# A change to a kernel

A Trainium2 kernel in raw Bass. Each change is traced through the code before it is run; then its result is given, and at the end why.

## The inputs

From the reference program:

~~~python
D_MODEL = 1024
BATCH = 1
SEQ = 256
DEPTH = 1
RET_HEADS = 4
RET_QK_DIM = 128
RET_V_DIM = 256
RET_CHUNK = 128
ROPE_BASE = 10000.0
MOBA_HEADS = 8
MOBA_HEAD_DIM = 128
MOBA_BLOCK = 256
MOBA_TOPK = 3
MOBA_Q_CHUNK = 16
D_FF = 2816
CONV_WIDTH = 3
NORM_EPS = 1e-6
RET_QK = RET_HEADS * RET_QK_DIM
RET_V = RET_HEADS * RET_V_DIM
MOBA_W = MOBA_HEADS * MOBA_HEAD_DIM
IN_SPLITS = (RET_QK, RET_QK, RET_V, RET_V, MOBA_W, MOBA_W, MOBA_W)
D_IN = RET_QK * 2 + RET_V * 2 + MOBA_W * 3
kernel_name = "hybrid_retention_moba_convffn"
_drawn_inputs = setup_inputs
def setup_inputs(seed: int = 0) -> dict:
    key = jax.random.key(seed)
    ks = jax.random.split(key, 18)
    f32 = jnp.float32
    def nrm(k, shape, fan_in):
        return jax.random.normal(k, shape, f32) * (fan_in ** -0.5)
    def gain(k, shape):
        return 1.0 + 0.02 * jax.random.normal(k, shape, f32)
    def small(k, shape):
        return 0.02 * jax.random.normal(k, shape, f32)
    L = DEPTH
    return {
        "x": jax.random.normal(ks[0], (BATCH, SEQ, D_MODEL), f32),
        "attn_norm": gain(ks[1], (L, D_MODEL)),
        "w_in": nrm(ks[2], (L, D_MODEL, D_IN), D_MODEL),
        "ret_norm_gain": gain(ks[3], (L, RET_V)),
        "ret_norm_bias": small(ks[4], (L, RET_V)),
        "moba_q_gain": gain(ks[5], (L, MOBA_HEAD_DIM)),
        "moba_k_gain": gain(ks[6], (L, MOBA_HEAD_DIM)),
        "w_ret_o": nrm(ks[7], (L, RET_V, D_MODEL), RET_V),
        "w_moba_o": nrm(ks[8], (L, MOBA_W, D_MODEL), MOBA_W),
        "w_gate": nrm(ks[9], (L, D_MODEL, 2 * D_MODEL), D_MODEL),
        "b_gate": small(ks[10], (L, 2 * D_MODEL)),
        "w_out": nrm(ks[11], (L, D_MODEL, D_MODEL), D_MODEL),
        "ffn_norm": gain(ks[12], (L, D_MODEL)),
        "w_up": nrm(ks[13], (L, D_MODEL, 2 * D_FF), D_MODEL),
        "conv_w": nrm(ks[14], (L, CONV_WIDTH, 2 * D_FF), CONV_WIDTH),
        "conv_b": small(ks[15], (L, 2 * D_FF)),
        "w_down": nrm(ks[16], (L, D_FF, D_MODEL), D_FF),
    }
def setup_inputs(seed=0):
    import zlib
    import numpy as np
    out = dict(_drawn_inputs(seed))
    spreads = {}
    factors = {'attn_norm': 3.532,
     'ret_norm_gain': 8.0,
     'ret_norm_bias': 8.0,
     'moba_q_gain': 8.0,
     'moba_k_gain': 8.0,
     'b_gate': 8.0,
     'ffn_norm': 12.365,
     'conv_b': 12.013}
    for name, (base, spread) in spreads.items():
        noise = np.random.default_rng([zlib.crc32(name.encode()), seed]).standard_normal(out[name].shape)
        drawn = base * np.exp(spread * noise) if base else spread * noise
        out[name] = __import__('jax').numpy.asarray(drawn.astype(out[name].dtype))
    for name, factor in factors.items():
        out[name] = (out[name] * factor).astype(out[name].dtype)
    return out
~~~

## The kernel

This version passes the check below. Parts that the changes do not touch are left out, as marked.

~~~python
import math
import numpy as np
import concourse.bass as bass
from concourse import mybir
from contextlib import ExitStack
P = 128
SEQ, D = 256, 1024
NT = SEQ // P
KT = D // P
RET_HEADS, RET_QK, RET_V = 4, 128, 256
MOBA_HEADS, HEAD = 8, 128
D_FF = 2816
# ... lines 13 to 15 left out
SLOTS = 4
# ... lines 17 to 23 left out
QK_SCALE = 1.0 / math.sqrt(HEAD)
MASKED = -3.0e38
(V_R0, V_R1, Q_R, K_R, G_R0, G_R1, Q_M0, Q_M1, K_M0, K_M1, V_M0, V_M1,
 GATE_R0, GATE_R1, RET_O0, RET_O1, GATE_M0, GATE_M1, MOBA_O0, MOBA_O1,
 OUT0, OUT1, UP0) = range(23)
TOKEN_BLOCKS = (V_R0, V_R1, Q_M0, Q_M1, K_M0, K_M1, V_M0, V_M1, OUT0, OUT1, UP0)
DOWN_FIRST_HALF = 2 * (UP0 + UP_BLOCKS)
OUT_PIECES = ((0, 0, 512), (0, 512, 1024), (1, 0, 512), (1, 512, 768), (1, 768, 1024))
HALVES = DOWN_FIRST_HALF + DOWN_HALVES
# ... lines 33 to 39 stand in the diff
    return UNITS[name][0] + j
COL_Q_GAIN, COL_K_GAIN, COL_RET_GAIN, COL_RET_BIAS, COL_GATE_BIAS, COL_CONV = 0, 1, 2, 10, 18, 34
CONV_COLS = 16 * UP_BLOCKS
COLS = COL_CONV + CONV_COLS
def hybrid_layer(nc, x, x_chan0, x_chan1, x_chan2, x_chan3, weights, gain_row_in, cols, ident_in, mask_in, rotary_in, decay_in, out):
    f32 = mybir.dt.float32
    f32r = mybir.dt.float32r
    u16 = mybir.dt.uint16
    ALU = mybir.AluOpType
# ... lines 49 to 51 left out
    with ExitStack() as ctx:
        def sb(name, shape, dt=f32):
            return ctx.enter_context(nc.sbuf_tensor(name, shape, dt))
        def sem(name):
            return ctx.enter_context(nc.semaphore(name))
        raw = [sb(f"w_raw{r}", [P, HALF_ELEMS]) for r in range(SLOTS)]
        inv_x = sb("inv_x", [P, 2])
        h_hi = sb("h_hi", [P, KT, SEQ], f32r)
        h_lo = sb("h_lo", [P, KT, SEQ], f32r)
        a_hi = sb("a_hi", [P, D_FF // P, SEQ], f32r)
        a_lo = sb("a_lo", [P, D_FF // P, SEQ], f32r)
# ... lines 63 to 79 left out
        area = sb("area", [P, 8192])
        x_head = sb("xs", [P, 2 * KT + 2048])
        w_pair = [w_pair0, w_pair1, w_pair2, w_pair3]
        xs, gain_col = x_head[:, 2 * KT:], x_head[:, 0:KT]
        ys = sb("ys", [P, 2048])
# ... lines 85 to 87 left out
        cos_t = area[:, 0:256]
        sin_t = area[:, 256:512]
        rotary = area[:, 0:512]
        decay = area[:, 512:2048]
        ret_t = area[:, 0:2048].rearrange("p (k s) -> p k s", k=KT)
        gates = area[:, 0:2048].rearrange("p (k s) -> p k s", k=KT)
        qr_t = area[:, 2048:3072].rearrange("p (h s) -> p h s", h=RET_HEADS)
        kr_t = area[:, 3072:4096].rearrange("p (h s) -> p h s", h=RET_HEADS)
        v_r = [part[:, KT:2 * KT, :].rearrange("p (t h) d -> p t h d", t=NT) for part in (a_hi, a_lo)]
        ret_p = [part[:, 0:6, :].rearrange("p k s -> p (k s)").rearrange("p (h s) -> p h s", h=RET_HEADS)
                 for part in (a_hi, a_lo)]
        qm_t = area[:, 2048:4096].rearrange("p (h s) -> p h s", h=MOBA_HEADS)
        km_t = area[:, 4096:6144].rearrange("p (h s) -> p h s", h=MOBA_HEADS)
        g_t = area[:, 6144:8192].rearrange("p (k s) -> p k s", k=KT)
        v_m = area[:, 6144:8192].rearrange("p (t d) -> p t d", t=NT)
        probs_t = area[:, 2048:5120].rearrange("p (h s) -> p h s", h=MOBA_HEADS)
        gain_row = area[:, 5120:6144]
        PAD = 2
        u_in = area[:, 0:2 * 4 * (PAD + SEQ)].rearrange("p (b m s) -> p b m s", b=2, m=4)
        conv = area[:, 2064:2064 + 2048].rearrange("p (b m s) -> p b m s", b=2, m=4)
        xg_hi, xg_lo = a_hi[:, 0:KT, :], a_lo[:, 0:KT, :]
        square_out = a_hi[:, 2 * KT:2 * KT + 4, :].rearrange("p k s -> p (k s)")
        square_out2 = a_lo[:, 2 * KT:2 * KT + 4, :].rearrange("p k s -> p (k s)")
        discard = a_hi[:, 2 * KT:2 * KT + 4, :].rearrange("p k (i c) -> p (k i) c", c=P)
        prod = area[:, 6144:7168].rearrange("p (b m s) -> p b m s", b=2, m=2)
        x_tok = xs[:, :].rearrange("p (t d) -> p t d", t=NT)
        x_t = xs[:, :].rearrange("p (k s) -> p k s", k=KT)
        hn_t = area[:, 2048:4096].rearrange("p (k s) -> p k s", k=KT)
        y_tok = ys[:, :].rearrange("p (t d) -> p t d", t=NT)
        qn = xs[:, :].rearrange("p (b t d) -> p b t d", b=2, t=NT)
        ret_probs = xs[:, 0:1536].rearrange("p (h s) -> p h s", h=4)
# ... lines 119 to 124 stand in the diff
                  for part in (area[:, 5120:6144], ys[:, 1024:2048])]
        bank = [ctx.enter_context(nc.psum_tensor(f"bank{i}", [P, 512], f32)) for i in range(8)]
        raw_loaded = [sem(f"raw_loaded{r}") for r in range(SLOTS)]
        head_loaded = {(n, q): raw_loaded[n] if q == cuts[-2] else sem(f"head_loaded{n}{q}")
                       for n, cuts in enumerate(HEAD_CUTS) for q in cuts[:-1]}
        x_chan_loaded = [sem(f"x_chan_loaded{c}") for c in range(len(X_PIECES))]
        xg_hi_ready = sem("xg_hi_ready")
        xg_lo_ready = sem("xg_lo_ready")
# ... lines 133 to 140 left out
        unit_made = sem("unit_made")
        unit_read = [sem(f"unit_read{k}") for k in range(4)]
# ... lines 143 to 157 left out
        gn_stats_ready = sem("gn_stats_ready")
        gn_rstd_ready = sem("gn_rstd_ready")
        sums_qk = sem("sums_qk")
        inv_qk_ready = sem("inv_qk_ready")
        ret_affine = sem("ret_affine")
        ret_gated = sem("ret_gated")
        ret_hi_ready = sem("ret_hi_ready")
        ret_split = sem("ret_split")
# ... lines 166 to 171 stand in the diff
        merged_split = sem("merged_split")
        out_summed = sem("out_summed")
        sums_x2 = sem("sums_x2")
        inv_x2_ready = sem("inv_x2_ready")
        xn2_ready = sem("xn2_ready")
        up_summed = sem("up_summed")
        h2_hi_ready = sem("h2_hi_ready")
        pads_ready = sem("pads_ready")
# ... lines 180 to 196 left out
        def ubank(u):
            return bank[4 + u % 4]
        def wait_unit_read(eng, u):
            eng.wait_ge(unit_read[u % 4], u // 4 + 1)
# ... lines 201 to 206 left out
        def w_parts(n, r=None):
            r = n % SLOTS if r is None else r
# ... lines 209 to 216 left out
        def _(sp):
            def load_quarters(n, q0):
                q1 = q0 + HEAD_CUTS[n][1]
                part = weights[n, 32 * q0:32 * q1, :].rearrange("g (s c) -> (g s) c", c=512 * (q1 - q0))
                sp.dma_start(raw[n][:, 512 * q0:512 * q1], part).then_inc(head_loaded[n, q0], 16)
            def load_x_chan(c, piece):
                k0, k1 = X_PIECES[c]
                a, z = 2 * KT + SEQ * k0 if k0 else 0, 2 * KT + SEQ * k1
                sp.dma_start(x_head[:, a:z], piece).then_inc(x_chan_loaded[c], 16)
# ... lines 226 to 236 left out
            for q in (0, 2):
                for n in (2, 3):
                    load_quarters(n, q)
                if q == 0:
                    for t in range(NT):
                        sp.dma_start(y_tok[:, t, :], x_view[:, t, :]).then_inc(x_loaded[t], 16)
            sp.dma_start(ident[:, :], ident_in).then_inc(ident_loaded, 16)
            for r in range(SLOTS):
                sp.wait_ge(lo_ready, r + 1)
                sp.dma_start(raw[r][:, :], weights[SLOTS + r]).then_inc(raw_loaded[r], 16)
                if r == 0:
                    sp.dma_start(rotary, rotary_in).then_inc(rotary_loaded, 16)
                if r == SLOTS - 1:
                    sp.dma_start(decay, decay_in).then_inc(tables_loaded, 16)
                    sp.dma_start(mask[:, :], mask_in).then_inc(tables_loaded, 16)
                    sp.dma_start(col[:, :], cols).then_inc(tables_loaded, 16)
            def turn_queries(q, t):
# ... lines 254 to 268 stand in the diff
            for n in range(SLOTS * (ROUNDS + 1), HALVES):
                sp.wait_ge(lo_ready, n - SLOTS + 1)
                sp.dma_start(raw[n % SLOTS][:, :], weights[n]).then_inc(raw_loaded[n % SLOTS], 16)
            for q, (t, c0, c1) in enumerate(OUT_PIECES):
                sp.wait_ge(out_ready, q + 1)
                sp.dma_start(out_view[:, t, c0:c1], y_tok[:, t, c0:c1]).then_inc(stored, 16)
            sp.wait_ge(stored, 16 * len(OUT_PIECES))
        @block.gpsimd
        def _(pool):
# ... lines 278 to 285 left out
            def split_words(q):
                for t in range(NT):
                    wait_bank_read(pool, Q_M0 + q, t)
                    if q:
                        pool.wait_ge(unit_made, unit("ret_t1", 1) + 1)
                    nc.gpsimd.tensor_copy(planes[q][:, t], qn[:, q, t].bitcast(u16).rearrange("p (c w) -> p w c", w=2))\
                        .then_inc(planes_ready, 1)
            nc.gpsimd.memset(w_parts(SLOTS - 1)[1][:, 0:P].bitcast(f32), 0.0).then_inc(zeros_ready, 1)
# ... lines 294 to 297 left out
            pool.wait_ge(gn_stats_ready, 1)
            inv_sqrt(gn_rstd[:, :], gn_mv[:, :, 1], 1.0, 8).then_inc(gn_rstd_ready, 1)
            for q in range(4):
                pool.wait_ge(sums_qk, 2 * (q + 1))
                inv_sqrt(inv_qk[:, q, :], ss_qk[:, q, :], 1.0 / HEAD, 8).then_inc(inv_qk_ready, 1)
                if q == 0:
                    split_words(0)
                    pool.wait_ge(tables_loaded, 48)
                    nc.gpsimd.tensor_tensor(col[:, COL_K_GAIN:COL_K_GAIN + 1], col[:, COL_K_GAIN:COL_K_GAIN + 1],
# ... lines 307 to 313 stand in the diff
                pool.wait_ge(sums_x2, 2 * t + 1)
                step(nc.gpsimd.tensor_scalar(inv_x2[:, t:t + 1], ss_x2[:, 2 * t:2 * t + 1], 1.0 / D, EPS,
                                             ALU.mult, ALU.add))
                pool.wait_ge(sums_x2, 2 * t + 2)
                step(nc.gpsimd.tensor_scalar(inv_x2[:, t:t + 1], ss_x2[:, 2 * t + 1:2 * t + 2], 1.0 / D,
                                             inv_x2[:, t:t + 1], ALU.mult, ALU.add))
                nc.gpsimd.tensor_tensor(inv_x2[:, t:t + 1], inv_x2[:, t:t + 1], neg_half[:, 0:1], ALU.pow)\
                    .then_inc(inv_x2_ready, 1)
        @block.tensor
        def _(pe):
# ... lines 324 to 327 left out
            def start_unit(name, j):
                u = unit(name, j)
                if u >= 4:
                    wait_unit_read(pe, u - 4)
                return ubank(u)
            def token_half(out_banks, n, tiles, first, last):
                hi, lo = (w.rearrange("p (k c) -> p k c", k=4) for w in w_parts(n))
                for kk, t in [(kk, t) for kk in range(4) for t in range(NT)]:
                    k = tiles[kk]
                    s_hi, s_lo = (part[:, k, P * t:P * t + P] for part in (h_hi, h_lo))
# ... lines 338 to 342 left out
            def value_products(k):
                for b in (V_R0, V_R1):
# ... lines 345 to 359 left out
                    for t in range(NT):
                        ins = mm(value_bank(b, t), xg_hi[:, k, P * t:P * t + P], lo, start=False, stop=(k == KT - 1))
# ... lines 362 to 371 left out
            def channel_half(banks, n, slot, r_hi, r_lo, h):
                hi, lo = (w.rearrange("p (k c) -> p k c", k=4) for w in w_parts(n, slot))
                for m in range(4):
                    o = banks[m // 2][:, SEQ * (m % 2):SEQ * (m % 2) + SEQ]
                    for kk in range(4):
# ... lines 377 to 380 left out
                        ins = mm(o, s_lo, r_hi[:, k, :], start=False, stop=(k == KT - 1 and m % 2 == 1))
                return ins
            def channel_block(b, r_hi, r_lo, between=None):
                for h in range(2):
                    n = 2 * b + h
                    pe.wait_ge(lo_ready, n + 1)
                    if b == G_R0:
                        pe.wait_ge(h_ready, h + 1)
                    if h == 0:
                        wait_bank_free(b)
                    channel_half([block_bank(b, 0), block_bank(b, 1)], n, n % SLOTS, r_hi, r_lo, h)\
                        .then_inc(half_used, 1)
                    if h == 0 and between:
                        between()
            def transposes(name, j, pieces):
                o = start_unit(name, j)
                for c, piece in enumerate(pieces):
                    ins = nc.tensor.transpose(o[:, P * c:P * c + P], piece, ident[:, :])
                ins.then_inc(unit_made, 1)
# ... lines 400 to 404 left out
            zeros = w_parts(SLOTS - 1)[1][:, 0:P]
# ... lines 406 to 411 left out
            def inv_rows():
# ... lines 413 to 418 left out
                ins.then_inc(unit_made, 1)
            def tail_ret_scores():
                for h in range(RET_HEADS):
# ... lines 422 to 426 left out
                    mm(o[:, SEQ:SEQ + P], kr_t[:, h, P:SEQ], qr_t[:, h, P:SEQ], start=False, stop=True)\
                        .then_inc(unit_made, 1)
# ... lines 429 to 433 left out
            def tail_ret_out():
                wait_bank_read(pe, V_R0, 1)
                wait_bank_read(pe, V_R1, 1)
                for h in range(RET_HEADS):
                    pe.wait_ge(ret_p_split, h + 1)
                    o = start_unit("ret_out", h)
                    v0, v1 = ([part[:, t, h, :] for part in v_r] for t in range(NT))
                    p0, p1, p2 = ([part[:, h, P * c:P * c + P] for part in ret_p] for c in range(3))
                    split_product(o[:, 0:RET_V], p0, v0, True, False)
                    split_product(o[:, RET_V:2 * RET_V], p1, v0, False, False)
                    split_product(o[:, RET_V:2 * RET_V], p2, v1, False, True).then_inc(unit_made, 1)
            def tail_ret_transpose(g):
                for j in range(2):
                    i = 2 * g + j
                    wait_unit_read(pe, unit("ret_out", i))
                    transposes(f"ret_t{g}", j,
                               [y_tok[:, t, P * k:P * k + P] for k in (2 * i, 2 * i + 1) for t in range(NT)])
            def tail_scores(g):
                for j in range(4):
                    h = 4 * g + j
                    if j == 0:
                        pe.wait_ge(queries_joined, 2 * g + 2)
                        wait_unit_read(pe, unit(f"k_m{g}", 1))
                    o = start_unit(f"scores{g}", j)
# ... lines 458 to 468 stand in the diff
                for j in range(2):
# ... lines 470 to 476 stand in the diff
                                 start=False, stop=(i == 1))
                    ins.then_inc(unit_made, 1)
            for k in range(KT):
                value_products(k)
                if k == 6:
                    inv_rows()
            channel_block(Q_R, xg_hi, xg_lo)
            channel_block(K_R, xg_hi, xg_lo)
            channel_block(G_R0, h_hi, h_lo)
            tail_ret_scores()
            channel_block(G_R1, h_hi, h_lo)
# ... lines 488 to 491 left out
            token_block(K_M0)
            tail_ret_transpose(1)
            token_block(K_M1)
            head_transposes("k_m0", K_M0, qn[:, 0])
            token_block(V_M0)
            head_transposes("k_m1", K_M1, qn[:, 1])
            token_block(V_M1)
            tail_scores(0)
# ... lines 500 to 511 stand in the diff
            channel_block(MOBA_O1, a_hi[:, KT:2 * KT], a_lo[:, KT:2 * KT])
            def one_tile(o, n, t, kh, first, last, after=None):
                hi, lo = (w.rearrange("p (k c) -> p k c", k=4) for w in w_parts(n))
                for kk in range(4):
                    k = 4 * kh + kk
                    s_hi, s_lo = (part[:, k, P * t:P * t + P] for part in (h_hi, h_lo))
                    mm(o, s_hi, hi[:, kk, :], start=(first and kk == 0), stop=False)
                    mm(o, s_hi, lo[:, kk, :], start=False, stop=False)
# ... lines 520 to 530 left out
            for t in range(NT):
                for q in range(4):
# ... lines 533 to 541 left out
                    elif t == 1:
# ... lines 543 to 545 left out
            for t in range(NT):
                wait_bank_read(pe, OUT0, t)
                o = block_bank(UP0, t)
                for h in range(2):
                    n = 2 * UP0 + h
                    pe.wait_ge(lo_ready, n + 1)
                    wait_unit_read(pe, unit(f"h2_t{t}", h))
# ... lines 553 to 556 left out
                    elif t == 1:
                        ins.then_inc(half_used, 1)
            def up_half(b, n, free, slot, jj, h):
# ... lines 560 to 562 left out
                channel_half([bank[2 * jj], bank[2 * jj + 1]], n, slot, h_hi, h_lo, h).then_inc(half_used, 1)
# ... lines 564 to 568 left out
            with pe.Fori(1, UP_BLOCKS // 2) as i:
# ... lines 570 to 574 left out
            for j in range(DOWN_HALVES):
# ... lines 576 to 580 left out
                if last:
                    for t, first, end in OUT_PIECES:
# ... lines 583 to 588 left out
                        for kk in range(2):
                            s_hi, s_lo = (a[:, 2 * j + kk, P * t:P * t + P] for a in (a_hi, a_lo))
# ... lines 591 to 595 left out
                for kk, t in [(kk, t) for kk in range(2) for t in range(NT)]:
                    k = 2 * j + kk
                    s_hi, s_lo = (a[:, k, P * t:P * t + P] for a in (a_hi, a_lo))
# ... lines 599 to 606 left out
        def _(act):
            A = nc.scalar.activation
            nc.scalar.preload_act_table(ACT.Square)
            def split(n, r=None, count=None):
                r = n % SLOTS if r is None else r
                act.wait_ge(raw_loaded[r], 16 * (n // SLOTS + 1) if count is None else count)
                if not isinstance(n, int) or n >= SLOTS:
                    act.wait_ge(half_used, n - (SLOTS - 1))
                A(w_parts(n, r)[0], raw[r][:, :], ACT.Copy).then_inc(hi_ready, 1)
            def split_quarter(n, q):
# ... lines 617 to 619 left out
                A(w_parts(n)[0][:, c], raw[n][:, c], ACT.Copy).then_inc(piece_hi, 1)
            def xg_high(k):
                A(xg_hi[:, k, :], x_t[:, k, :], ACT.Identity, scale=gain_col[:, k:k + 1]).then_inc(xg_hi_ready, 1)
            for c, (k0, k1) in enumerate(X_PIECES):
                act.wait_ge(x_chan_loaded[c], 16)
                for k in range(k0, k1):
# ... lines 626 to 628 left out
                    if k == 5:
                        for t, scratch in enumerate((square_out, square_out2)):
                            act.wait_ge(x_loaded[t], 16)
                            A(scratch, y_tok[:, t, :], ACT.Square, accum_out=ss_x[:, t:t + 1]).then_inc(sums_x[t], 1)
            def copy_block(b, dst):
                for t in range(NT):
                    act.wait_ge(half_used, 2 * b + 2)
                    A(dst(t), block_bank(b, t)[:, :], ACT.Copy).then_inc(bank_read[b % 2], 1)
            def ret_values_high(b):
                for t in range(NT):
# ... lines 639 to 641 left out
                    A(v_r[0][:, t, h:h + 2, :], value_bank(b, t).rearrange("p (h d) -> p h d", h=2), ACT.Identity,
                      scale=inv_x[:, t:t + 1]).then_inc(v_hi_ready, 1)
            def ret_probs_high():
                for h in range(RET_HEADS):
                    wait_unit_read(act, unit("ret_scores", h))
                    A(ret_p[0][:, h, :], ret_probs[:, h, :], ACT.Copy).then_inc(ret_p_hi_ready, 1)
            def h_high():
                for kh in range(2):
# ... lines 650 to 652 left out
                    else:
                        wait_unit_read(act, unit("inv_row", 0))
                    A(h_hi[:, k, :], hn_t[:, k, :], ACT.Copy).then_inc(h_hi_ready, 1)
            def keys_read(g):
                act.wait_ge(gains_ready, 1)
                act.wait_ge(queries_joined, 2)
                for t in range(NT):
                    u = unit(f"k_m{g}", t)
                    act.wait_ge(unit_made, u + 1)
                    A(km_t[:, 4 * g:4 * g + 4, P * t:P * t + P], ubank(u)[:, :].rearrange("p (h s) -> p h s", h=4),
                      ACT.Identity, scale=col[:, COL_K_GAIN:COL_K_GAIN + 1]).then_inc(unit_read[u % 4], 1)
            def silu_gates(b):
                act.wait_ge(half_used, 2 * b + 2)
                for j in range(2):
                    k = 4 * (b - G_R0) + 2 * j
                    A(g_t[:, k:k + 2, :], block_bank(b, j)[:, :].rearrange("p (m s) -> p m s", m=2), ACT.Silu)\
                        .then_inc(bank_read[b % 2], 1)
            def square_heads(b):
# ... lines 671 to 673 left out
                for t in range(NT):
                    for h in range(4):
                        ins = A(discard[:, 4 * t + h, :], block_bank(b, t)[:, HEAD * h:HEAD * h + HEAD], ACT.Square,
                                accum_out=ss_qk[:, b - Q_M0, 4 * t + h:4 * t + h + 1])
                    ins.then_inc(sums_qk, 1)
            def sigmoid_gates(b, first, bias):
                act.wait_ge(half_used, 2 * b + 2)
                for j in range(2):
                    if first == GATE_M0:
                        wait_bank_read(act, RET_O1, 1)
                    for i in range(2):
                        k = 4 * (b - first) + 2 * j + i
                        c = COL_GATE_BIAS + bias + k
                        ins = A(gates[:, k, :], block_bank(b, j)[:, SEQ * i:SEQ * i + SEQ], ACT.Sigmoid,
                                bias=col[:, c:c + 1])
                    ins.then_inc(bank_read[b % 2], 1)
            def ret_read(g):
                for j in range(2):
                    u = unit(f"ret_t{g}", j)
                    act.wait_ge(unit_made, u + 1)
                    for i in range(2):
                        k = 4 * g + 2 * j + i
                        ins = A(ret_t[:, k, :], ubank(u)[:, SEQ * i:SEQ * i + SEQ], ACT.Identity,
                                scale=col[:, COL_RET_GAIN + k:COL_RET_GAIN + k + 1],
                                bias=col[:, COL_RET_BIAS + k:COL_RET_BIAS + k + 1])
                    ins.then_inc(unit_read[u % 4], 1)
                for j in range(2 * g, 2 * g + 2):
                    act.wait_ge(ret_gated, j + 1)
                    A(a_hi[:, 2 * j:2 * j + 2, :], ret_t[:, 2 * j:2 * j + 2, :], ACT.Copy).then_inc(ret_hi_ready, 1)
            def exps(g):
                act.wait_ge(neg_max_ready, g + 1)
                for j in range(4):
                    for c, (lo_c, hi_c) in enumerate(((0, P), (P, P + SEQ))):
                        i = 8 * g + 2 * j + c
# ... lines 708 to 718 stand in the diff
                    k = KT + 4 * g + 2 * j
                    act.wait_ge(unit_made, u + 1)
                    A(a_hi[:, k:k + 2, :], ubank(u)[:, :].rearrange("p (m s) -> p m s", m=2), ACT.Copy)\
                        .then_inc(attn_hi_ready, 1)
            def merged_high(b):
                for j in range(2):
                    i = 2 * (b - MOBA_O0) + j
                    act.wait_ge(merged_ready, i + 1)
                    A(h_hi[:, 2 * i:2 * i + 2, :], merged[:, 2 * i:2 * i + 2, :], ACT.Copy).then_inc(merged_hi_ready, 1)
            def square_x2(t, c):
                wait_bank_read(act, OUT0 + c, t)
                A(y_tok[:, t, 512 * c:512 * c + 512], x_tok[:, t, 512 * c:512 * c + 512], ACT.Square,
                  accum_out=ss_x2[:, 2 * t + c:2 * t + c + 1]).then_inc(sums_x2, 1)
            def h2_high(t):
                for kh in range(2):
                    u = unit(f"h2_t{t}", kh)
                    act.wait_ge(unit_made, u + 1)
                    A(h_hi[:, 4 * kh:4 * kh + 4, P * t:P * t + P],
                      ubank(u)[:, :].rearrange("p (k s) -> p k s", k=4), ACT.Copy).then_inc(h2_hi_ready, 1)
            def up_tok_read(t):
# ... lines 739 to 742 left out
                A(y_tok[:, t, 0:512], block_bank(UP0, t)[:, :], ACT.Copy).then_inc(up_tok_ready, 1)
            first = {
                V_R1: lambda: (ret_values_high(V_R0), ret_values_high(V_R1)),
                G_R0: lambda: silu_gates(G_R0), G_R1: lambda: silu_gates(G_R1),
                Q_M0: lambda: square_heads(Q_M0),
                Q_M1: lambda: square_heads(Q_M1), K_M0: lambda: square_heads(K_M0),
                K_M1: lambda: (keys_read(0), square_heads(K_M1)),
                V_M0: lambda: (keys_read(1),
                               copy_block(V_M0, lambda t: v_m[:, t, 0:512])),
# ... lines 752 to 759 stand in the diff
            second = {
                V_R1: h_high, G_R0: ret_probs_high,
# ... lines 762 to 768 stand in the diff
                    split(2 * b + 4)
                first.get(b, lambda: None)()
                if b != MOBA_O1:
                    split(2 * b + 4)
                second.get(b, lambda: None)()
                split(2 * b + 5)
            square_x2(0, 0)
            square_x2(0, 1)
            split(2 * UP0)
# ... lines 778 to 786 left out
            def up_read(jj, used, conv_before, read, conv_col):
# ... lines 788 to 790 left out
                for j in range(2):
                    A(u_in[:, jj, 2 * j:2 * j + 2, PAD:PAD + SEQ],
                      bank[2 * jj + j][:, :].rearrange("p (m s) -> p m s", m=2), ACT.Copy)
                    for i in range(2):
                        m = 2 * j + i
                        ins = A(conv[:, jj, m, :], bank[2 * jj + j][:, SEQ * i:SEQ * i + SEQ], ACT.Identity,
# ... lines 797 to 799 left out
            def up_silu(jj, read):
                act.wait_ge(conv_gate_done, read)
                A(conv[:, jj, 0:2, :], conv[:, jj, 0:2, :], ACT.Silu).then_inc(silu_done, 1)
            def up_high(jj, k, ready):
                act.wait_ge(prod_ready, ready)
                A(a_hi[:, k, :], prod[:, jj, :, :], ACT.Copy).then_inc(a_hi_ready, 1)
            def up_chan_read():
                for t in range(NT):
# ... lines 808 to 810 left out
                    u = unit("up_chan", t)
                    act.wait_ge(unit_made, u + 1)
                    A(u_in[:, 0, :, PAD + P * t:PAD + P * t + P], ubank(u)[:, :].rearrange("p (m s) -> p m s", m=4),
                      ACT.Copy).then_inc(up_in_ready, 1)
                act.wait_ge(up_in_ready, NT)
                for j in range(2):
                    for m in (2 * j, 2 * j + 1):
                        c = COL_CONV + 4 * m
                        ins = A(conv[:, 0, m, :], u_in[:, 0, m, PAD:PAD + SEQ], ACT.Identity,
# ... lines 820 to 829 left out
            with act.Fori(1, UP_BLOCKS // 2) as i:
                for jj in range(2):
# ... lines 832 to 834 left out
                    split(i * 4 + (2 * UP0 + 4 + r), r, i * 16 + 16 * ((2 * UP0 + 4) // SLOTS + 1))
                    up_high(jj, bass.ds(i * 4 + 2 * jj, 2), i * 2 + (jj + 1))
                    r = 2 * jj + 1
                    split(i * 4 + (2 * UP0 + 4 + r), r, i * 16 + 16 * ((2 * UP0 + 4) // SLOTS + 1))
# ... lines 839 to 845 left out
        def _(dve):
# ... lines 847 to 854 left out
            def split(n, r=None):
                r = n % SLOTS if r is None else r
# ... lines 857 to 869 left out
            def scale_tables():
                u = unit("inv_row", 0)
                dve.wait_ge(unit_made, u + 1)
                dve.wait_ge(rotary_loaded, 16)
                for table in (cos_t, sin_t):
                    ins = tt(table, table, ubank(u)[:, 0:SEQ], ALU.mult)
                step(ins)
            def normalise():
                u = unit("inv_row", 0)
                for k in range(KT):
                    ins = stt(out=hn_t[:, k, :], in0=x_t[:, k, :], scalar=gain_col[:, k:k + 1], in1=ubank(u)[:, 0:SEQ],
# ... lines 881 to 883 left out
                ins.then_inc(unit_read[u % 4], 1)
            def h_low():
                for kh in range(2):
                    k = slice(4 * kh, 4 * kh + 4)
                    dve.wait_ge(h_hi_ready, kh + 1)
                    tt(h_lo[:, k, :], hn_t[:, k, :], h_hi[:, k, :].bitcast(f32), ALU.subtract).then_inc(h_ready, 1)
# ... lines 890 to 900 left out
            def sine_parts(j):
                return ys[:, 512 * j:512 * j + 512].rearrange("p (h s) -> p h s", h=2)
# ... lines 903 to 919 left out
            def decays():
                dve.wait_ge(tables_loaded, 48)
                for h in range(RET_HEADS):
                    u = unit("ret_scores", h)
                    dve.wait_ge(unit_made, u + 1)
                    tt(ret_probs[:, h, :], ubank(u)[:, 0:3 * P], decay[:, 3 * P * h:3 * P * h + 3 * P], ALU.mult)\
                        .then_inc(unit_read[u % 4], 1)
# ... lines 927 to 938 left out
            def group_stats():
                for h in range(RET_HEADS):
                    dve.wait_ge(unit_made, unit("ret_out", h) + 1)
                    for t in range(NT):
                        ins = nc.vector.bn_stats(gn_stats[:, 2 * h + t, :],
                                                 ubank(unit("ret_out", h))[:, RET_V * t:RET_V * t + RET_V])
# ... lines 945 to 949 left out
            def group_norm():
                dve.wait_ge(gn_rstd_ready, 1)
                for h in range(RET_HEADS):
                    u = unit("ret_out", h)
                    for t in range(NT):
                        i = 2 * h + t
                        ins = ts(y_tok[:, t, RET_V * h:RET_V * h + RET_V], ubank(u)[:, RET_V * t:RET_V * t + RET_V],
                                 gn_mv[:, i, 0:1], gn_rstd[:, i:i + 1], ALU.subtract, ALU.mult)
                    ins.then_inc(unit_read[u % 4], 1)
# ... lines 959 to 968 left out
            def join_words(q, t):
                dve.wait_ge(queries_turned[q][t], 16)
                dst = qm_t[:, 4 * q:4 * q + 4, P * t:P * t + P].bitcast(u16)
                nc.vector.tensor_copy(dst.rearrange("p h (s w) -> p w h s", w=2), turned[q][:, t])\
                    .then_inc(queries_joined, 1)
            def ret_gate(g):
                for j in range(2 * g, 2 * g + 2):
                    wait_unit_read(dve, unit(f"ret_t{g}", j % 2))
                    k = slice(2 * j, 2 * j + 2)
                    tt(ret_t[:, k, :], ret_t[:, k, :], g_t[:, k, :], ALU.mult).then_inc(ret_gated, 1)
            def ret_low(g):
                for j in range(2 * g, 2 * g + 2):
                    k = slice(2 * j, 2 * j + 2)
                    dve.wait_ge(ret_hi_ready, j + 1)
                    tt(a_lo[:, k, :], ret_t[:, k, :], a_hi[:, k, :].bitcast(f32), ALU.subtract).then_inc(ret_split, 1)
            def masked_max(g):
                for j in range(4):
                    u = unit(f"scores{g}", j)
                    dve.wait_ge(unit_made, u + 1)
                    for c, (lo_c, hi_c) in enumerate(((0, P), (P, P + SEQ))):
                        i = 8 * g + 2 * j + c
                        ins = nc.vector.tensor_tensor_reduce(
                            out=probs[g][:, j, lo_c:hi_c], in0=ubank(u)[:, lo_c:hi_c],
                            in1=mask[:, 2 * P - (hi_c - lo_c):2 * P], scale=1.0, scalar=MASKED,
                            op0=ALU.add, op1=ALU.max, accum_out=row_max[:, i:i + 1])
                    ins.then_inc(unit_read[u % 4], 1)
                wait_unit_read(dve, unit(f"scores{g}", 3))
                ts(neg_max[:, 8 * g:8 * g + 8], row_max[:, 8 * g:8 * g + 8], -QK_SCALE, None, ALU.mult)\
                    .then_inc(neg_max_ready, 1)
            def normalise_probs(g):
                dve.wait_ge(exp_done, g + 1)
                step(nc.vector.reciprocal(inv_sum[:, 8 * g:8 * g + 8], row_sum[:, 8 * g:8 * g + 8]))
                for j in range(4):
                    for c, (lo_c, hi_c) in enumerate(((0, P), (P, P + SEQ))):
                        i = 8 * g + 2 * j + c
# ... lines 1004 to 1009 stand in the diff
                    k = slice(KT + 4 * g + 2 * j, KT + 4 * g + 2 * j + 2)
                    dve.wait_ge(attn_hi_ready, 2 * g + j + 1)
                    tt(a_lo[:, k, :], ubank(u)[:, :].rearrange("p (m s) -> p m s", m=2), a_hi[:, k, :].bitcast(f32),
                       ALU.subtract).then_inc(unit_read[u % 4], 1)
# ... lines 1014 to 1020 stand in the diff
                    k = slice(4 * (b - RET_O0) + 2 * j, 4 * (b - RET_O0) + 2 * j + 2)
                    tt(merged[:, k, :], block_bank(b, j)[:, :].rearrange("p (m s) -> p m s", m=2), gates[:, k, :],
                       ALU.mult).then_inc(bank_read[b % 2], 1)
                wait_bank_read(dve, b, 1)
            def gate_moba(b):
                dve.wait_ge(half_used, 2 * b + 2)
                if b == MOBA_O0:
                    wait_bank_read(dve, GATE_M0, 1)
                    wait_bank_read(dve, GATE_M1, 1)
# ... lines 1030 to 1040 left out
                def low(j):
                    i, k = parts(j)
                    dve.wait_ge(merged_hi_ready, i + 1)
                    tt(h_lo[:, k, :], merged[:, k, :], h_hi[:, k, :].bitcast(f32), ALU.subtract)\
# ... lines 1045 to 1068 left out
            def h2_low(t):
                for kh in range(2):
                    u = unit(f"h2_t{t}", kh)
                    dve.wait_ge(h2_hi_ready, 2 * t + kh + 1)
                    part = (slice(None), slice(4 * kh, 4 * kh + 4), slice(P * t, P * t + P))
                    tt(h_lo[part], ubank(u)[:, :].rearrange("p (k s) -> p k s", k=4), h_hi[part].bitcast(f32),
                       ALU.subtract).then_inc(unit_read[u % 4], 1)
            first = {
                V_R1: lambda: (ret_values_low(V_R0), ret_values_low(V_R1)),
# ... lines 1078 to 1084 stand in the diff
                V_R0: lambda: (scale_tables(), normalise()), V_R1: h_low,
                G_R0: ret_probs_low,
                G_R1: group_norm,
                Q_M0: lambda: qk_norm(Q_M0), Q_M1: lambda: (qk_norm(Q_M1), ret_gate(0), ret_low(0)),
                K_M0: lambda: (qk_norm(K_M0), ret_gate(1), ret_low(1)),
                K_M1: lambda: qk_norm(K_M1),
                V_M1: lambda: normalise_probs(0), GATE_R0: lambda: normalise_probs(1),
                RET_O0: lambda: gate_ret(RET_O0),
            }
            for b in range(OUT0):
                if b == MOBA_O1:
                    split(2 * b + 4)
                first.get(b, lambda: None)()
                if b != MOBA_O1:
# ... lines 1099 to 1104 stand in the diff
                    rotate_sums(Q_R)
            residual(0, 0)
            residual(0, 1)
            normalise2(0)
            split(2 * UP0)
            split(2 * UP0 + 1)
            residual(1, 0)
            h2_low(0)
            residual(1, 1)
# ... lines 1114 to 1135 left out
            def up_low(jj, k, ready):
                dve.wait_ge(a_hi_ready, ready)
                tt(a_lo[:, k, :], prod[:, jj, :, :], a_hi[:, k, :].bitcast(f32), ALU.subtract).then_inc(a_split, 1)
# ... lines 1139 to 1150 left out
            with dve.Fori(1, UP_BLOCKS // 2) as i:
# ... lines 1152 to 1214 left out
    return rotary, decay, mask, np.eye(P, dtype=np.float32)
def kernel(x, attn_norm, w_in, ret_norm_gain, ret_norm_bias, moba_q_gain, moba_k_gain, w_ret_o, w_moba_o,
# ... lines 1217 to 1223 left out
    x_chan = a["x"][0].T.reshape(KT, P, SEQ).transpose(1, 0, 2).reshape(P, KT * SEQ)
    arrays = {
        "x": a["x"][0],
        "x_chan0": np.concatenate([_columns(a["attn_norm"][0]), np.zeros((P, KT), np.float32), x_chan[:, 0:SEQ]], 1),
# ... lines 1228 to 1244 left out
~~~

## The check

Each version is built for the chip and then run in the instruction-level simulator with its race detector on. The run must end, and the outputs must be finite and agree with the reference within bounds. A version can fail by a data race, a semaphore race, a deadlock, NaN or inf, wrong values, a read of memory that it has not written, or a refusal by the build. The simulator fills memory that was never written with NaN and refuses most reads of bytes that still belong to an earlier tile. The race detector takes semaphore waits and drains, with what follows from them, as order. Queue order serves between TensorE's matmuls and transposes, except in the row-tile case below; on another engine it does not order a compute instruction's write after an earlier compute instruction's read, whatever the distance. It also counts as data races, when nothing orders them, two engines on one PSUM bank and 32-partition quadrant, reads included; two matmuls from different row tiles of one tiling mode into one bank and quadrant; and two Pool instructions in which different Q7 cores both read or both write the same 16 partitions, the cores being counted from each operand's start partition. A wait on an engine's compute instruction covers its earlier compute instructions. Most reads of SBUF or PSUM bytes last written under another tensor's name are refused, padding included.

## Change 1, to the kernel above

~~~diff
--- before.py
+++ after.py
@@ -33,7 +33,7 @@
 UNITS = {}
 for _name, _count in (("inv_row", 1), ("ret_scores", 4), ("ret_out", 4), ("ret_t0", 2),
                       ("ret_t1", 2), ("k_m0", 2), ("k_m1", 2), ("scores0", 4), ("scores1", 4),
-                      ("probs0", 4), ("moba_out0", 2), ("probs1", 4), ("moba_out1", 2), ("h2_t0", 2), ("h2_t1", 2),
+                      ("moba_out0", 2), ("moba_out1", 2), ("h2_t0", 2), ("h2_t1", 2),
                       ("up_chan", 2)):
     UNITS[_name] = (sum(c for _, c in UNITS.values()), _count)
 def unit(name, j):
@@ -119,6 +119,10 @@
         probs = [xs[:, 0:1536].rearrange("p (h s) -> p h s", h=4),
                  ys[:, 0:1536].rearrange("p (h s) -> p h s", h=4)]
         merged = ys[:, :].rearrange("p (k s) -> p k s", k=KT)
+        PAIR = 2 * 3 * P
+        pair_planes = [[area[:, 3584:3584 + PAIR], area[:, 5120:5120 + PAIR]], [xs[:, 0:PAIR], area[:, 5120:5120 + PAIR]]]
+        pair_turned = [[area[:, 4352:4352 + PAIR], area[:, 2048:2048 + PAIR]],
+                       [xs[:, PAIR:2 * PAIR], area[:, 3584:3584 + PAIR]]]
         planes = [part.bitcast(u16).rearrange("p (t w c) -> p t w c", t=NT, w=2)
                   for part in (area[:, 4096:5120], ys[:, 0:1024])]
         turned = [part.bitcast(u16).rearrange("p (t w h s) -> p t w h s", t=NT, w=2, h=4)
@@ -166,6 +170,9 @@
         neg_max_ready = sem("neg_max_ready")
         exp_done = sem("exp_done")
         probs_ready = sem("probs_ready")
+        pair_planes_ready = sem("pair_planes_ready")
+        pair_was_turned = [[sem(f"pair_was_turned{g}{j}") for j in range(2)] for g in range(2)]
+        pairs_joined = sem("pairs_joined")
         attn_hi_ready = sem("attn_hi_ready")
         merged_ready = sem("merged_ready")
         merged_hi_ready = sem("merged_hi_ready")
@@ -254,15 +261,25 @@
                 sp.wait_ge(planes_ready, 2 * q + t + 1)
                 sp.dma_start(turned[q][:, t].rearrange("p w h s -> p (w h) s"),
                              planes[q][:, t].rearrange("p w c -> p (w c)"), transpose=True)                    .then_inc(queries_turned[q][t], 16)
+            def turn_pairs(g):
+                for j in range(2):
+                    sp.wait_ge(pair_planes_ready, 2 * g + j + 1)
+                    if g:
+                        sp.wait_ge(pair_was_turned[0][0], 16)
+                    sp.dma_start(pair_turned[g][j].bitcast(u16).rearrange("p (b s) -> p b s", s=P),
+                                 pair_planes[g][j].bitcast(u16), transpose=True).then_inc(pair_was_turned[g][j], 16)
+            LAST_TURN = 2 * GATE_R1 + 9
             ROUNDS = (HALVES - SLOTS) // SLOTS
             TURN_FIRST = 2 * Q_M0 + 9
             TURNS = {TURN_FIRST: (0, 0), TURN_FIRST + 2: (0, 1), TURN_FIRST + 4: (1, 0), TURN_FIRST + 6: (1, 1)}
-            for n in range(2 * SLOTS, TURN_FIRST + 7):
+            for n in range(2 * SLOTS, LAST_TURN + 1):
                 sp.wait_ge(lo_ready, n - SLOTS + 1)
                 sp.dma_start(raw[n % SLOTS][:, :], weights[n]).then_inc(raw_loaded[n % SLOTS], 16)
                 if n in TURNS:
                     turn_queries(*TURNS[n])
-            with sp.Fori((TURN_FIRST + 7) // SLOTS - 1, ROUNDS) as i:
+                if n in (LAST_TURN - 2, LAST_TURN):
+                    turn_pairs(1 - (LAST_TURN - n) // 2)
+            with sp.Fori((LAST_TURN + 1) // SLOTS - 1, ROUNDS) as i:
                 for r in range(SLOTS):
                     sp.wait_ge(lo_ready, i * SLOTS + (r + 1))
                     sp.dma_start(raw[r][:, :], weights[i * SLOTS + (r + SLOTS)]).then_inc(raw_loaded[r], 16)
@@ -307,7 +324,17 @@
                                             col[:, COL_Q_GAIN:COL_Q_GAIN + 1], ALU.mult).then_inc(gains_ready, 1)
                 if q == 2:
                     split_words(1)
-            pool.wait_ge(unit_made, unit("probs0", 3) + 1)
+            pool.wait_ge(unit_made, unit("scores1", 3) + 1)
+            for g in range(2):
+                for j in range(2):
+                    pool.wait_ge(probs_ready, 4 * g + 2 * j + 2)
+                    if g and j:
+                        pool.wait_ge(pair_was_turned[0][1], 16)
+                    part = (ys if g else xs)[:, PAIR * j:PAIR * j + PAIR]
+                    nc.gpsimd.tensor_copy(pair_planes[g][j].bitcast(u16).rearrange("p (w c) -> p w c", w=2),
+                                          part.bitcast(u16).rearrange("p (c w) -> p w c", w=2))\
+                        .then_inc(pair_planes_ready, 1)
+            pool.wait_ge(pairs_joined, 4)
             pool.dma_start(x_tok, x_view).then_inc(x_again, 16)
             pool.dma_start(gain_row, gain_row_in.partition_broadcast(P)).then_inc(gain2_loaded, 16)
             for t in range(NT):
@@ -458,11 +485,8 @@
                     mm(o[:, 0:P], qm_t[:, h, 0:P], km_t[:, h, 0:P], start=True, stop=False)
                     mm(o[:, P:P + SEQ], qm_t[:, h, P:SEQ], km_t[:, h, :], start=False, stop=True)\
                         .then_inc(unit_made, 1)
-            def tail_probs(g):
-                for j in range(4):
-                    pe.wait_ge(probs_ready, 4 * g + j + 1)
-                    transposes(f"probs{g}", j, [probs[g][:, j, P * c:P * c + P] for c in range(3)])
             def tail_moba_out(g):
+                pe.wait_ge(pairs_joined, 2 * g + 2)
                 if g == 0:
                     wait_bank_read(pe, V_M0, 1)
                     wait_bank_read(pe, V_M1, 1)
@@ -470,7 +494,6 @@
                     o = start_unit(f"moba_out{g}", j)
                     for i in range(2):
                         h = 4 * g + 2 * j + i
-                        wait_unit_read(pe, unit(f"probs{g}", 2 * j + i))
                         v0, v1 = (v_m[:, t, HEAD * h:HEAD * h + HEAD] for t in range(NT))
                         mm(o[:, SEQ * i:SEQ * i + SEQ], v0, probs_t[:, h, 0:SEQ], start=(i == 0), stop=False)
                         ins = mm(o[:, SEQ * i + P:SEQ * i + SEQ], v1, probs_t[:, h, SEQ:SEQ + P],
@@ -500,12 +523,10 @@
             channel_block(GATE_R0, h_hi, h_lo)
             tail_scores(1)
             channel_block(GATE_R1, h_hi, h_lo)
-            tail_probs(0)
             pe.wait_ge(ret_split, 4)
-            channel_block(RET_O0, a_hi, a_lo, lambda: tail_moba_out(0))
-            tail_probs(1)
-            channel_block(RET_O1, a_hi, a_lo, lambda: tail_moba_out(1))
-            channel_block(GATE_M0, h_hi, h_lo)
+            channel_block(RET_O0, a_hi, a_lo)
+            channel_block(RET_O1, a_hi, a_lo, lambda: tail_moba_out(0))
+            channel_block(GATE_M0, h_hi, h_lo, lambda: tail_moba_out(1))
             channel_block(GATE_M1, h_hi, h_lo)
             wait_unit_read(pe, unit("moba_out1", 1))
             channel_block(MOBA_O0, a_hi[:, KT:2 * KT], a_lo[:, KT:2 * KT])
@@ -708,11 +729,6 @@
                         ins = A(probs[g][:, j, lo_c:hi_c], probs[g][:, j, lo_c:hi_c], ACT.Exp, scale=QK_SCALE,
                                 bias=neg_max[:, i:i + 1], accum_out=row_sum[:, i:i + 1])
                 ins.then_inc(exp_done, 1)
-            def probs_read(g):
-                for j in range(4):
-                    u = unit(f"probs{g}", j)
-                    act.wait_ge(unit_made, u + 1)
-                    A(probs_t[:, 4 * g + j, :], ubank(u)[:, 0:3 * P], ACT.Copy).then_inc(unit_read[u % 4], 1)
             def attn_read(g):
                 for j in range(2):
                     u = unit(f"moba_out{g}", j)
@@ -752,8 +768,8 @@
                 V_M1: lambda: copy_block(V_M1, lambda t: v_m[:, t, 512:1024]),
                 GATE_R0: lambda: exps(1),
                 GATE_R1: lambda: sigmoid_gates(GATE_R1, GATE_R0, 0),
-                RET_O0: lambda: (attn_read(0), probs_read(1)), RET_O1: lambda: attn_read(1),
-                GATE_M0: lambda: sigmoid_gates(GATE_M0, GATE_M0, KT),
+                RET_O1: lambda: attn_read(0),
+                GATE_M0: lambda: (attn_read(1), sigmoid_gates(GATE_M0, GATE_M0, KT)),
                 GATE_M1: lambda: sigmoid_gates(GATE_M1, GATE_M0, KT),
                 MOBA_O0: lambda: merged_high(MOBA_O0), MOBA_O1: lambda: merged_high(MOBA_O1),
             }
@@ -762,7 +778,6 @@
                 Q_M1: lambda: ret_read(0), K_M0: lambda: ret_read(1),
                 V_M1: lambda: exps(0),
                 GATE_R0: lambda: sigmoid_gates(GATE_R0, GATE_R0, 0),
-                GATE_R1: lambda: probs_read(0),
             }
             for b in range(OUT0):
                 if b == MOBA_O1:
@@ -1004,6 +1019,14 @@
                         ins = ts(probs[g][:, j, lo_c:hi_c], probs[g][:, j, lo_c:hi_c], inv_sum[:, i:i + 1], None,
                                  ALU.mult)
                     ins.then_inc(probs_ready, 1)
+            def join_pairs(g):
+                for j in (1, 0):
+                    dve.wait_ge(pair_was_turned[g][j], 16)
+                    nc.vector.tensor_copy(
+                        probs_t[:, 4 * g + 2 * j:4 * g + 2 * j + 2, :].bitcast(u16)
+                        .rearrange("p h (s w) -> p w h s", w=2),
+                        pair_turned[g][j].bitcast(u16).rearrange("p (w h s) -> p w h s", w=2, h=2))\
+                        .then_inc(pairs_joined, 1)
             def attn_low(g):
                 for j in range(2):
                     u = unit(f"moba_out{g}", j)
@@ -1014,7 +1037,7 @@
             def gate_ret(b):
                 dve.wait_ge(half_used, 2 * b + 2)
                 if b == RET_O0:
-                    dve.wait_ge(unit_made, unit("probs1", 3) + 1)
+                    dve.wait_ge(pair_planes_ready, 4)
                     wait_bank_read(dve, GATE_R0, 1)
                     wait_bank_read(dve, GATE_R1, 1)
                 for j in range(2):
@@ -1078,7 +1101,7 @@
                 Q_R: lambda: rotate(Q_R), K_R: lambda: (rotate(K_R), rotate_sums(K_R)),
                 G_R0: decays, G_R1: group_stats,
                 V_M1: lambda: masked_max(0), GATE_R0: lambda: masked_max(1),
-                RET_O0: lambda: attn_low(0), RET_O1: lambda: (gate_ret(RET_O1), attn_low(1)),
+                RET_O1: lambda: (gate_ret(RET_O1), attn_low(0)), GATE_M0: lambda: attn_low(1),
                 MOBA_O0: lambda: gate_moba(MOBA_O0), MOBA_O1: lambda: gate_moba(MOBA_O1),
             }
             second = {
@@ -1099,6 +1122,8 @@
                     split(2 * b + 4)
                 second.get(b, lambda: None)()
                 split(2 * b + 5)
+                if b in (GATE_R1, RET_O0):
+                    join_pairs(b - GATE_R1)
                 if Q_M1 <= b <= V_M0:
                     join_words(*divmod(b - Q_M1, 2))
                 if b == Q_R:
~~~

### Trace

1. Inventory in diff order.
 - `UNITS`: `probs0` and `probs1` (4 units each) are removed.
 - New views: `pair_planes`, `pair_turned`, each 768 fp32 per partition, over `area` and `xs`.
 - New semaphores: `pair_planes_ready`, four `pair_was_turned`, `pairs_joined`.
 - SP: `turn_pairs(g)` issues DMA transposes; the unrolled load loop now runs to `LAST_TURN`, and the `Fori` start moves.
 - Pool: four plane copies, then `pairs_joined >= 4` before the `x_tok` and `gain_row` loads.
 - PE: `tail_probs` is removed; `tail_moba_out` waits on `pairs_joined` and moves one block later.
 - ACT: `probs_read` is removed; `attn_read` moves.
 - DVE: `join_pairs` is added; `gate_ret` waits on `pair_planes_ready`; `attn_low` moves.

2. Unit numbering. Counts before the removal are 1+4+4+2+2+2+2+4+4 = 25, so `scores1` is units 21–24, `moba_out0` is 25–26 and `moba_out1` is 27–28. Each removed group was a multiple of 4, so each surviving unit keeps its bank residue. `start_unit` for 25 waits for unit 21 through `wait_unit_read(pe, u - 4)`. `masked_max(1)` increments that one. Units 27 and 28 wait for 23 and 24, from the same function. The banks hold.

3. SP load indices. `GATE_R1` is 13, so `LAST_TURN` = 35. The unrolled loop covers n = 8..35. The loop start is 36//4 - 1 = 8, whose first load is `weights[8*4 + 0 + 4]` = 36. No half is skipped or repeated. `turn_pairs` is called at n = 33 with g = 1 - 2//2 = 0, and at n = 35 with g = 1.

4. Can SP, Pool and DVE wait in a circle?
 - At n = 33 SP has needed `lo_ready >= 30`, then waits `pair_planes_ready` 1 and 2.
 - Pool needs `scores1` finished, which PE issues after `GATE_R0` (halves 24, 25), and `probs_ready` 2 and 4, from DVE's `normalise_probs(0)` at `V_M1`.
 - For g = 1 Pool needs `probs_ready` 6 and 8, from `normalise_probs(1)` at `GATE_R0`, and `pair_was_turned[0][1]`, which SP has already issued.
 - DVE reaches `join_pairs(0)` after `split(30)` and `split(31)`, whose loads precede n = 33. At n = 35 SP needs `lo_ready >= 32`, i.e. through half 31, made before that join.
 - `join_pairs(1)` follows `split(33)`, which by the ACT line needs `half_used >= 30`, i.e. RET_O0's halves 28 and 29; these no longer contain a tail.
 - PE's `tail_moba_out(0)` sits in RET_O1 and needs 2 joins; `tail_moba_out(1)` in GATE_M0 needs 4.
 No cycle appears.

5. Transpose layout. A plane is u16 `[128, 1536]`, ordered (w, c) with c = 768 = 2 heads × 384. The output view is 12 blocks of 128. Reading it as `(w h s)` with h = 2, s = 384 gives three query-by-key blocks per head. The join destination `p h (s w) -> p w h s` interleaves the words back, so `probs_t[:, h, 128c + q]` matches the old transposes. The dtype is 2-byte, the partition count is a multiple of 16 and the destination is SBUF. All turns are issued by SP, so they form one transpose stream in the sense of the Trainium skill's page on DMA.

6. Byte map, in fp32 columns of `area`: `probs_t` head h starts at 2048 + 384h. Heads 0,1 are 2048–2816, heads 2,3 are 2816–3584, heads 4,5 are 3584–4352, heads 6,7 are 4352–5120. Turned buffers: [0][0] is 4352–5120, [0][1] is 2048–2816, [1][0] is `xs` 768–1536, [1][1] is 3584–4352. Planes: [0][0] is 3584–4352, [0][1] and [1][1] are 5120–5888, [1][0] is `xs` 0–768.

7. First plane writes over `qm_t` (2048–4096) and `km_t` (4096–6144): may PE still read them? Pool waits `unit("scores1", 3) + 1`, after the last score matmul, and SP's turned writes follow `pair_planes_ready`. That one closes. `v_m` at 6144 is untouched.

8. DMA reuse. SP's [1][0] write to `xs` 768–1536 follows Pool's g = 0, j = 1 read, because SP has waited `pair_planes_ready` 2. SP's [1][1] write to 3584–4352 follows the [0][0] transpose's read via `pair_was_turned[0][0]`. Pool's rewrite of 5120–5888 is held by `if g and j: pool.wait_ge(pair_was_turned[0][1], 16)`. All ordered.

9. Pool's g = 1, j = 0 copy writes `pair_planes[1][0]` = `xs[:, 0:768]`. The g = 0, j = 0 copy read exactly `xs[:, 0:768]` as its `part`. What orders the write after that read? The only wait newly taken just before it is `probs_ready >= 6`, from `normalise_probs(1)`. DVE runs that at GATE_R0, before `join_pairs(0)`, and no printed wait there depends on Pool's plane copies. The `pair_was_turned[0][1]` wait comes only at j = 1, one copy later. Only Pool queue order separates the two, and the check does not accept that for a write after a read. This is an unordered pair.

10. `join_pairs(0)` runs j = 1 first: it reads 2048–2816 and writes heads 2,3 at 2816–3584. Then j = 0 reads 4352–5120 and writes heads 0,1 at 2048–2816, the very bytes the previous DVE copy read. Between them stands only `dve.wait_ge(pair_was_turned[0][0], 16)`, a transpose completion that SP issued before [0][1] and that depends on no join. `pairs_joined` is incremented by the first copy but DVE never waits on it. The order (1, 0) thus relies on DVE queue order alone.

11. `join_pairs(1)` repeats this: j = 1 reads 3584–4352, and j = 0 writes heads 4,5 at 3584–4352. The intervening wait is `pair_was_turned[1][0]`, issued before [1][1]. The Trainium skill's page on VectorE calls the drain after each op a start-to-start gap and not a data-visibility fence, so it supplies no semaphore order, and no explicit drain is printed there.

12. Group crossing. `join_pairs(0)`'s read of 4352–5120 against `join_pairs(1)`'s write of heads 6,7 there is also DVE against DVE. The printed lines between them are splits and `gate_ret(RET_O0)`, which waits itself on `bank_read`; that self-wait covers earlier DVE instructions. This pair closes.

13. Remaining readers. Pool's `x_tok` and `gain_row` loads follow `pairs_joined >= 4`, after DVE's last reads of `xs`, and the planes in 5120–5888 were consumed before the joins. `gate_ret` writes `merged` over `ys` after `pair_planes_ready >= 4`, which covers Pool's reads of `ys`. PE reads `probs_t` after 2 or 4 joins. These are closed.

14. Weighing. Values, layout, loads and wait cycles look sound. Three overwrites follow a read on the same non-TensorE engine with no covering wait: Pool's `xs[0:768]`, and the two join pairs at 2048–2816 and 3584–4352. They lack order on every schedule, so the expected first failure is a data race, either at Pool's g = 1, j = 0 copy or at the second copy of `join_pairs(0)`.

Verdict before the run: it fails with a data race (chance of passing: 8 in 100).

### Result

The version failed with a data race.

~~~text
RaceCondition: Single-core race (core 0)
WRITE(xs) without proper synchronization with prior op READ(xs) which is Pool instruction #27, but this WRITE is only synchronized with Pool instructions through #26.
Prior Instruction I-264 :  PL TensorCopy wait:S[probs_ready]>=2 out=[dt.uint16@area_set+7168:[[16384, 128], [1, 1536]]] in=[dt.uint16@xs_set+32:[[4128, 128], [1, 2], [2, 768]]]  update:S[pair_planes_ready]++1
Current Instruction I-268 :  PL TensorCopy wait:S[probs_ready]>=6 out=[dt.uint16@xs_set+32:[[4128, 128], [1, 1536]]] in=[dt.uint16@ys_set:[[4096, 128], [1, 2], [2, 768]]]  update:S[pair_planes_ready]++1
~~~

## Trying a fix

Step 9 found this fault: I-264, Pool instruction #27, is the g = 0, j = 0 copy reading `xs`, and I-268, which waits `probs_ready` >= 6, is the g = 1, j = 0 copy writing it. The same slip in `join_pairs`, steps 10 and 11, is mended too.

~~~diff
--- before.py
+++ after.py
@@ -329,4 +329,6 @@
                 for j in range(2):
                     pool.wait_ge(probs_ready, 4 * g + 2 * j + 2)
+                    if g and j == 0:
+                        pool.wait_ge(pair_planes_ready, 2)
                     if g and j:
                         pool.wait_ge(pair_was_turned[0][1], 16)
@@ -1023,4 +1025,6 @@
                 for j in (1, 0):
                     dve.wait_ge(pair_was_turned[g][j], 16)
+                    if j == 0:
+                        dve.wait_ge(pairs_joined, 2 * g + 1)
                     nc.vector.tensor_copy(
                         probs_t[:, 4 * g + 2 * j:4 * g + 2 * j + 2, :].bitcast(u16)
~~~

`pair_planes_ready` >= 2 covers both g = 0 copies before `xs[:, 0:PAIR]` is overwritten. `pairs_joined` >= 1 and >= 3 cover the j = 1 join before each j = 0 join. Each count comes from instructions already issued on the waiting engine, so no new deadlock arises. The remaining risk is a second fault behind this one, such as a reader in a left-out line or the word order of the transposed planes; the traced waits make that the less likely outcome. Chance of passing: 77 in 100.

The patched version passed the check.

The run confirms that the Pool wait removes the reported race and that the two added waits bring no deadlock or wrong value in the simulator; the patched version was not run on a chip. It does not show whether the check needed the `join_pairs` wait, since no run had the Pool hunk alone. The patch cures the fault and keeps the change whole. It gives up the start of three copies before the earlier ones on their engine have completed. Dropping `and j` from Pool's condition on `pair_was_turned[0][1]` would also order the Pool pair (not run): SP issues that transpose only after `pair_planes_ready` >= 2. It would leave the join pairs as they were.

## Why change 1 failed

The check's own rule decides the case: off TensorE, queue order does not order a compute instruction's write after an earlier compute instruction's read, so a semaphore wait or a drain, or what follows from them, has to order the write after the read. No such order existed here. Before the change no Pool copy read or wrote the probabilities: PE transposed them into PSUM and ACT copied them to `probs_t`. Pool waited for the last `probs0` transpose before it loaded `x_tok` over `xs`.

On a chip this pair likely does no harm (not run). Both operands start at partition 0, so each Q7 core touches only its own partitions, and the Trainium skill's GPSIMD page says a core starts instruction N+1 after finishing its share of N.

The trace in hindsight. Step 9 decided it and holds: it names the bytes, the `probs_ready >= 6` wait and the late `pair_was_turned[0][1]`.

The recounts agree: units 25–28, `LAST_TURN` 35, first loop load 36, and the `probs_t` head ranges.

The second fault, in steps 10 and 11, is not shown by the message. The patched version orders both join pairs, so its pass does not tell whether they would have been reported. The pass supports the wait and layout conclusions of steps 4 and 5 in the simulator. Step 12 relies on `wait_bank_read`, whose body is left out.

To carry over. When an instruction overwrites bytes that an earlier instruction on the same non-TensorE engine read, look for a semaphore wait or a drain that orders the write after that read, directly or through other engines, and check that any condition on it includes the first reusing trip.
